# A change to a kernel

A Trainium2 kernel in raw Bass. Each change is traced through the code before it is run; then its result is given, and at the end why.

## The inputs

From the reference program:

~~~python
D_MODEL = 1024
BATCH = 1
SEQ = 512
DEPTH = 1
CHUNK = 64
Q_BLOCK = 128
EPS = 1e-6
NEG_INF = -1e30
N_ATTN_HEADS = 8
HEAD_DIM = D_MODEL // (2 * N_ATTN_HEADS)
V_HEAD_DIM = 2 * HEAD_DIM
QK_WIDTH = N_ATTN_HEADS * 2 * HEAD_DIM
ATTN_WIDTH = N_ATTN_HEADS * V_HEAD_DIM
D_RNN = (5 * D_MODEL) // 4
RNN_BLOCK = 64
N_RNN_BLOCKS = D_RNN // RNN_BLOCK
CONV_WIDTH = 4
RG_C = 8.0
N_BRANCH = 2
IN_SPLITS = (QK_WIDTH, 2 * QK_WIDTH, 2 * QK_WIDTH + ATTN_WIDTH,
             2 * QK_WIDTH + ATTN_WIDTH + D_RNN, 2 * QK_WIDTH + ATTN_WIDTH + 2 * D_RNN)
IN_COLS = 2 * QK_WIDTH + ATTN_WIDTH + 2 * D_RNN + N_BRANCH * D_MODEL
PEER_HEADS = 8
PEER_N_KEYS = 128
PEER_N_EXPERTS = PEER_N_KEYS ** 2
PEER_QDIM = 256
PEER_HALF = PEER_QDIM // 2
PEER_TOPK = 16
PEER_BLOCK = 128
MEM_LEN = 256
HEAD_DIM_2 = 64
ATTN_WIDTH_2 = D_MODEL // 2
N_Q_HEADS = ATTN_WIDTH_2 // HEAD_DIM_2
N_KV_HEADS = N_Q_HEADS // 4
Q_PER_KV = N_Q_HEADS // N_KV_HEADS
WINDOW = 128
BLOCK = 128
def setup_inputs(seed=0):
    out = dict(first_inputs(seed))
    for name, value in second_inputs(seed + 1).items():
        if name != "x":
            out[name + "_2"] = value
    return out
def setup_inputs(seed=0):
    import zlib
    import numpy as np
    out = dict(_drawn_inputs(seed))
    spreads = {}
    factors = {'b_gate': 4.836,
     'q_norm_g': 3.118,
     'k_norm_g': 2.879,
     'lambda_k2': 5.692,
     'subln_g': 2.781,
     'b_rg_a': 8.0,
     'b_rg_x': 8.0,
     'g_ffn1_2': 2.948,
     'g_mix_2': 3.229,
     'g_q_2': 8.0,
     'g_k_2': 8.0,
     'sinks_2': 200.0,
     'b_dw_2': 17.972,
     'g_conv_ln_2': 17.658,
     'b_conv_ln_2': 44.163,
     'g_mem_2': 8.0,
     'g_mq_2': 8.0,
     'g_mk_2': 8.0,
     'g_ffn2_2': 3.291}
    for name, (base, spread) in spreads.items():
        noise = np.random.default_rng([zlib.crc32(name.encode()), seed]).standard_normal(out[name].shape)
        drawn = base * np.exp(spread * noise) if base else spread * noise
        out[name] = jnp.asarray(drawn.astype(out[name].dtype))
    for name, factor in factors.items():
        out[name] = (out[name] * factor).astype(out[name].dtype)
    return out
~~~

## The kernel

This version passes the check below. Parts that the changes do not touch are left out, as marked.

~~~python
from contextlib import ExitStack
import concourse.bass as bass
from concourse import mybir
F32 = mybir.dt.float32
F32R = mybir.dt.float32r
BF16 = mybir.dt.bfloat16
U32 = mybir.dt.uint32
I32 = mybir.dt.int32
ALU = mybir.AluOpType
ACT = mybir.ActivationFunctionType
AX_X = mybir.AxisListType.X
T = 512
# ... lines 13 to 28 left out
    return at
NP = _cols()
C_ID, C_ONE, C_BLK, C_IOTA, C_PERM, C_MASK2, C_MASK1, C_INVF, C_EPS, C_EPS2, C_HPI, NC_ = (
    0, 128, 256, 384, 512, 640, 896, 960, 961, 962, 963, 964)
FG = [(0, 8), (8, 8), (16, 6)]
# ... lines 34 to 40 stand in the diff
        if c < 10:
            u += [("w_in", x + c + i, 1024) for i in range(2) for x in (24, 34)]
        if 0 < c < 8:
            u += [("w_in", 50 + c + i, 1024) for i in range(2)]
        if c == 10:
# ... lines 46 to 57 left out
    for step in peer_order():
        if step[0] == "pq":
            u += [("w_pq", 2 * step[1] + step[2], 1024)] + [("w_pq", 1, 1024)] * (step[1:] == (0, 0))
        elif step[0] == "sk":
# ... lines 62 to 80 left out
    def __init__(self, sem, step=1):
        self.sem, self.step, self.n, self.at = sem, step, 0, {}
    def up(self, *names):
        self.n += self.step
        for name in names:
            self.at[name] = self.n
        return self.sem
class Blank:
    def then_inc(self, sem, n):
        return self
# ... lines 91 to 99 left out
    def wait_ge(self, signal, name):
        counting = not self.eng
        v = name if isinstance(name, int) else signal.at.get(name, 0) if counting else signal.at[name]
        if v > self.seen.get(id(signal), 0) and not counting:
            self.seen[id(signal)] = v
            self.eng.wait_ge(signal.sem, v)
# ... lines 106 to 110 left out
def f(ap):
    return ap.bitcast(F32)
# ... lines 113 to 169 left out
def peer_order():
    out, s = [], 0
    def u(n):
        nonlocal s
# ... lines 174 to 194 stand in the diff
    for q in range(128):
        out.append(("g", q))
        if q < 126:
            out.append(("rows", q + 2))
# ... lines 199 to 204 left out
def mixer_order():
    out, queries, mem, held, bank, before, at = [], set(), set(), set(), {}, {0: "ug", 1: "u"}, 0
    state = {"scores": -1}
    def take(x):
# ... lines 209 to 213 left out
        held.add(b)
        bank[x] = (b, before[b])
        before[b] = x
# ... lines 217 to 219 left out
        for part in "abc":
# ... lines 221 to 301 left out
def build(nc, a, out):
    with ExitStack() as ctx:
        signals = []
        def signal(name, step=1):
# ... lines 306 to 338 left out
        bank = [pb_t[:, 512 * i:512 * i + 512] for i in range(8)]
# ... lines 340 to 346 left out
        ident, ones, blk, iota = cst(C_ID, 128), cst(C_ONE, 128), cst(C_BLK, 128), cst(C_IOTA, 128)
        perm, invf, eps, eps2, hpi = cst(C_PERM, 128), cst(C_INVF, 1), cst(C_EPS, 1), cst(C_EPS2, 1), cst(C_HPI, 1)
        def cut(ap, n, w=512):
            return [ap[:, w * k:w * k + w] for k in range(n)]
        X = cut(X_t, 8)
        Hh, Hl = cut(H_t, 8), cut(H_t[:, 4096:8192], 8)
        scr = cut(scr_t, 10)
        pad = cut(pad_t, 2, 544)
        ST = ST_t[:, :]
# ... lines 356 to 363 left out
        def whi(j, o=0, n=None):
            return whl_t[:, j % NW * 2048 + o:j % NW * 2048 + o + (n or units[j][2])]
        def wlo(j, o=0, n=None):
            return whi(j, 1024 + o, n or units[j][2])
        def low(j):
            return pool_lo if pool_makes_low(units[j]) else w_lo, ("low", j)
        prod, act, dve, pool = signal("pe_products"), signal("act_results"), signal("dve_results"), signal("pool_results")
# ... lines 371 to 397 left out
        gh, gl, first_q = oh, ol, (sum_sq, one_sq)
        o_root = [scr[8]] * 7 + [scr[7]]
        mh, ml = cut(S_t[:, 8192:12288], 8), cut(S_t[:, 12288:16384], 8)
        qh, ql = [region(15360, 512), region(14336, 512)], [region(15872, 512), region(14848, 512)]
        vals = sm_t[:, 0:128].rearrange("p (c b k) -> p c b k", c=2, b=4)
        idxf = sm_t[:, 128:256].rearrange("p (c b k) -> p c b k", c=2, b=4)
        idxu = su_t[:, 0:128].rearrange("p (c b k) -> p c b k", c=2, b=4)
        posu, pt = su_t[:, 128:192], su_t[:, 192:256]
        I1, I2, TS = scr[0], scr[1], scr[2]
        I1v, I2v, TSv = (z.rearrange("p (b h k) -> p b h k", b=4, h=8) for z in (I1, I2, TS))
        hot1 = [cos_t[:, 384 * i:384 * i + 384] for i in range(2)]
        hot2 = [hot_t[:, 544 * i:544 * i + 512] for i in range(2)]
        share = cut(share_t, 2, 1024)
# ... lines 411 to 416 stand in the diff
            return f(high_t[:, k:k + 1])
        def low_share(k):
            return lows[k // 256][:, k % 256:k % 256 + 1]
        def ga(p):
# ... lines 421 to 463 left out
        def tensor(eng, e):
            q = Waits(eng, units)
            def triple(o, lh, ll, h, l, start, stop):
                e.matmul(o, lh, h, start=start, stop=False, skip_group_check=True)
                e.matmul(o, lh, l, start=False, stop=False, skip_group_check=True)
                return e.matmul(o, ll, h, start=False, stop=stop, skip_group_check=True)
            def linear(j, o, hh, hl, ready, done, ks=range(8), kk=8, n=T, start=True, stop=True):
                q.wait_ge(*low(j))
                for k in ks:
                    q.wait_ge(dve, ready[k])
                    c = slice(128 * k, 128 * k + 128)
                    last = triple(o[:, 0:n], whi(j)[:, c], wlo(j)[:, c], hh[k], hl[k],
                                  start and k == 0, stop and k == kk - 1)
                if k == kk - 1:
                    last.then_inc(prod.up(("w", j), done), 1)
            def two(j, outs, hh, hl, ready, done, tag=None):
                for k in range(8):
                    if k == 4 and tag:
                        sum_of(tag)
                    q.wait_ge(dve, ready[k])
                    c = slice(128 * k, 128 * k + 128)
                    for i in range(2):
                        q.wait_ge(*low(j + i))
                        last = triple(outs[i], whi(j + i)[:, c], wlo(j + i)[:, c], hh[k], hl[k], k == 0, k == 7)
                        if k == 7:
                            last.then_inc(prod.up(("w", j + i), done[i]), 1)
# ... lines 490 to 507 left out
            def rnn_products(pair):
                for c in pair:
# ... lines 510 to 517 left out
                    triple(bank[b], whi(j, 0, 128), wlo(j, 0, 128), cvh[c % 4], cvl[c % 4], True, True).then_inc(
# ... lines 519 to 521 left out
                    triple(bank[b + 1], whi(j, 128, 128), wlo(j, 128, 128), cvh[c % 4], cvl[c % 4], True, True).then_inc(
# ... lines 523 to 656 left out
            def merge():
                for m in range(8):
                    if m < 2:
                        q.wait_ge(act, ("exp", 30))
                    else:
                        q.wait_ge(dve, ("bra", m - 2))
# ... lines 663 to 672 left out
            def experts():
                q.wait_ge(act, ("o_sq", 7))
                h2 = [("h", "2", k) for k in range(8)]
                ju = None
                for step in choice:
                    what = step[0]
                    if what == "u":
                        i, k = step[1] // 8, step[1] % 8
                        if k == 0:
                            ju = q.unit("pu", i)
# ... lines 683 to 686 left out
                        linear(ju, bank[i % 2], Hh, Hl, h2, ("u", i), (k,))
                    elif what == "pq":
                        h, c = step[1:]
                        n = 2 * h + c
                        j = q.unit("w_pq", n)
                        if n == 0:
# ... lines 693 to 718 stand in the diff
                            c = slice(128 * b, 128 * b + 128)
                            last = e.transpose(bank[6][:, c], (I1, I2, TS)[z][:, c], ident)
                        last.then_inc(prod.up(("over", z)), 1)
                    elif what == "g":
                        n = step[1]
                        b = gbank[n % 3]
# ... lines 725 to 730 stand in the diff
                                            start=True, stop=True, skip_group_check=True)
                        last.then_inc(prod.up(("g", n)), 1)
                for g in range(16):
                    w = wac[g % 2]
                    for half in range(2):
                        for p in range(4):
# ... lines 737 to 739 left out
                            for i in range(2):
                                for d in range(4):
# ... lines 742 to 749 left out
                                    last = triple(bank[m], whi(j, 512 * i + 128 * d, 128), wlo(j, 512 * i + 128 * d, 128),
# ... lines 751 to 940 left out
        def scalar(eng, e):
# ... lines 942 to 952 left out
            def copy(o, x):
                return e.activation(o, x, ACT.Copy)
            def split(upto):
                while hi_done[0] < min(upto, len(units)):
# ... lines 957 to 959 left out
                    copy(whi(j), raw(j)).then_inc(w_hi.up(), 1)
                    hi_done[0] += 1
            def weights(name, i):
                split(q.unit(name, i) + NW - 1)
# ... lines 964 to 972 left out
            def norm(tag, xs, landed, sq, r, b, hi, mid=lambda: None, free=()):
# ... lines 974 to 978 left out
                for k in range(8):
# ... lines 980 to 982 left out
                    copy(hi[k], sq[k]).then_inc(act.up(("hhi", tag, k)), 1)
# ... lines 984 to 990 left out
            def rnn_gates(pair):
# ... lines 992 to 1010 left out
                for c in pair:
# ... lines 1012 to 1015 left out
                    copy(rh[c], rlf[c]).then_inc(act.up(("rnn_hi", c)), 1)
            def recurrence():
# ... lines 1018 to 1023 left out
                for c in range(0, 10, 2):
                    for d in (c, c + 1):
# ... lines 1026 to 1031 left out
                        copy(pad[i][:, 32:544], bank[i]).then_inc(act.up(("xr_raw", d)), 1)
# ... lines 1033 to 1035 left out
                        copy(cvh[d % 4], rhf[d]).then_inc(act.up(("conv_hi", d)), 1)
# ... lines 1037 to 1054 left out
            def first_attention():
                for step in attention:
# ... lines 1057 to 1069 left out
                    elif what == "v0":
# ... lines 1071 to 1079 left out
                        copy(qk[i][0], qkf[i][1]).then_inc(act.up(("q_hi", h)), 1)
                        q.wait_ge(dve, ("k_scaled", h))
                        copy(qk[i][2], qkf[i][3]).then_inc(act.up(("k_hi", h)), 1)
                    elif what == "vraw":
# ... lines 1084 to 1086 left out
                        copy(vvf[i][1], bank[0]).then_inc(act.up(("v_raw", h)), 1)
                        for o in step[2]:
                            q.wait_ge(dve, ("o_scaled", o))
                            copy(oh[o], olf[o]).then_inc(act.up(("o_hi", o)), 1)
                    elif what == "rows":
                        q.wait_ge(prod, ("rows", h))
                        copy(vv[i][0], bank[0]).then_inc(act.up(("v_hi", h)), 1)
                    elif what == "g1":
# ... lines 1095 to 1097 left out
                        copy(scr[9], bank[1]).then_inc(act.up(("gate_raw", h)), 1)
# ... lines 1099 to 1111 left out
                    elif what == "turn":
# ... lines 1113 to 1117 left out
                        copy(dts[n % 2][0][:, 0:keys], tbank[:, 0:keys]).then_inc(act.up(("turn_hi", n)), 1)
# ... lines 1119 to 1123 left out
                    elif what == "last":
# ... lines 1125 to 1127 left out
                        for o in step[1]:
                            q.wait_ge(dve, ("o_scaled", o))
                            copy(oh[o], olf[o]).then_inc(act.up(("o_hi", o)), 1)
            def merge():
                for m in range(8):
# ... lines 1133 to 1138 left out
                    copy(mh[m], s).then_inc(act.up(("merged_hi", m)), 1)
                for m in range(10):
                    if m < 8:
                        weights("w_out", m)
                    if m > 1:
                        gained("2", m - 2, ("x", "1", m - 2), "norm2_g", gh)
            def experts():
                norm("2", X, None, scr, scr[8], bank[7], Hh, lambda: split(unit_at["w_pq", 0] + NW - 1))
                for step in choice:
                    what = step[0]
                    if what == "u":
                        i, k = step[1] // 8, step[1] % 8
                        if k == 0:
                            weights("pu", i)
                        if k == 7:
                            q.wait_ge(prod, ("u", i))
                            if i > 2:
                                q.wait_ge(spilled[i % 3], ("act", i - 3))
                            run(ACT.Gelu_apprx_tanh, scr[7 + i % 3], bank[i % 2]).then_inc(act.up(("acts", i)), 1)
# ... lines 1158 to 1165 stand in the diff
                                q.wait_ge(prod, ("out", 7))
                                copy(qh[c], first_q[c]).then_inc(act.up(("pq_hi", c)), 1)
# ... lines 1168 to 1174 stand in the diff
                        q.wait_ge(dve, "shifted")
                        run(ACT.Exp, TS, TS).then_inc(act.up("shares"), 1)
                    elif step == ("over", 2):
                        q.wait_ge(prod, ("over", 2))
                        copy(high_t[:, :], bank[6]).then_inc(act.up("share_hi"), 1)
                    elif what == "rows":
                        n = step[1]
                        if n > 1:
# ... lines 1183 to 1192 stand in the diff
                acts(0)
                for g in range(16):
                    for half in range(2):
                        for p in range(4):
# ... lines 1197 to 1199 left out
                            elif half and g == 15:
                                gained("3", p, ("pv", 15, p), "g_ffn1_2", Hh)
                for k in range(4, 8):
                    gained("3", k, ("pv", 15, k), "g_ffn1_2", Hh)
            def acts(g, ps=range(4)):
                for p in ps:
# ... lines 1206 to 1211 left out
                    copy(wac[g % 2][0][:, 1024 * p:1024 * p + 1024], ga(n)[1]).then_inc(act.up(("wact_hi", n)), 1)
            def ffn(tag):
                f_ = "1" if tag == "3" else "2"
                beside = before_mixer() if tag == "3" else iter(())
                for gi in range(4):
                    for i in range(FG[gi][0], sum(FG[gi])) if gi < 3 else ():
# ... lines 1218 to 1227 left out
                        copy(hid(i)[0], s).then_inc(act.up(("hid_hi", tag, i)), 1)
# ... lines 1229 to 1245 left out
            def mixer():
# ... lines 1247 to 1255 left out
                for c in range(2):
                    q.wait_ge(prod, ("mem", 2 + c))
                    copy(mvlf[c], bank[4 + c][:, 0:256]).then_inc(act.up(("mv_raw", c)), 1)
# ... lines 1259 to 1264 left out
                copy(vlf, bank[1]).then_inc(act.up("v2_raw"), 1)
                root(("k2_ln", "k2_r"), bank[0], scr[8], 64, "ks2")
                for c in range(2):
# ... lines 1268 to 1272 left out
                    if c == 0:
                        q.wait_ge(dve, "k2_turned")
                        copy(kh, klf).then_inc(act.up("k2_hi"), 1)
                        q.wait_ge(prod, "v2_rows")
                        copy(vh, bank[0]).then_inc(act.up("v2_hi"), 1)
                for step in mixing:
# ... lines 1279 to 1295 left out
                    elif what == "qparts":
                        i = step[1]
                        q.wait_ge(dve, ("mq_turned", i) if i < 4 else ("mq_scaled", i))
                        copy(qd[i % 2][0], qdf[i % 2][1]).then_inc(act.up(("mq_hi", i)), 1)
# ... lines 1300 to 1303 left out
                    elif what == "mparts":
                        c = step[1]
                        q.wait_ge(dve, ("mk_scaled", c))
                        copy(mkh[c], mklf[c]).then_inc(act.up(("mk_hi", c)), 1)
                        q.wait_ge(prod, ("mr", c))
                        copy(mvh[c], bank[mixbank["mr", c][0]][:, 0:256]).then_inc(act.up(("mv_hi", c)), 1)
# ... lines 1310 to 1315 left out
                    elif what == "cend":
                        for c in range(2):
# ... lines 1318 to 1320 left out
                            copy(yh[4 + c], ylf[4 + c]).then_inc(act.up(("y_hi", 4 + c)), 1)
# ... lines 1322 to 1343 left out
                    elif what == "values":
# ... lines 1345 to 1348 left out
                        copy(ylf[row][64:128, t], obank[64:128, o + 128:o + 256]).then_inc(act.up(("mixed", n)), 1)
                        if n % 4 == 3:
                            q.wait_ge(act, ("mixed", n))
                            copy(yh[row], ylf[row]).then_inc(act.up(("y_hi", row)), 1)
# ... lines 1353 to 1364 left out
        def vector(eng, e):
            q, lo_done = Waits(eng, units), [0]
            def then(inst, *names):
                inst.then_inc(dve.up(*names), 1)
                q.wait_ge(dve, dve.n)
            def tt(o, x, y, op):
                return e.tensor_tensor(o, x, y, op)
            def ts(o, x, s1, op0, s2=None, op1=None):
                if op1 is None:
                    return e.tensor_scalar(o, x, s1, None, op0)
                return e.tensor_scalar(o, x, s1, s2, op0, op1)
            def stt(o, x, s, y, op0, op1):
                return e.scalar_tensor_tensor(out=o, in0=x, scalar=s, in1=y, op0=op0, op1=op1)
            def split(upto):
                while lo_done[0] < min(upto, len(units)):
# ... lines 1380 to 1384 left out
                    tt(wlo(j), raw(j), f(whi(j)), ALU.subtract).then_inc(w_lo.up(("low", j)), 1)
            def weights(name, i):
                split(q.unit(name, i) + NW - 1)
            def gained(tag, k, gain, hi, lo, done):
                q.wait_ge(act, ("ghi", tag, k))
                stt(lo[k], X[k], prm(gain, k), f(hi[k]), ALU.mult, ALU.subtract).then_inc(dve.up(done), 1)
            def norm(tag, xs, gains, sq, r, hi, lo, mid=lambda: None):
                mid()
                for k in range(9):
                    if k < 8:
                        q.wait_ge(act, ("rstd", tag))
                        stt(sq[k], xs[k], gains[k], r, ALU.mult, ALU.mult).then_inc(dve.up(("scaled", tag, k)), 1)
                    if k:
                        q.wait_ge(act, ("hhi", tag, k - 1))
                        tt(lo[k - 1], sq[k - 1], f(hi[k - 1]), ALU.subtract).then_inc(dve.up(("h", tag, k - 1)), 1)
            def gains(name):
                return [prm(name, k) for k in range(8)]
            def scalars():
# ... lines 1403 to 1407 left out
                e.tensor_reduce(sm_t[:, 1:2], sm_t[:, 192:256], AX_X, ALU.add).then_inc(dve.up("lambda_sums"), 1)
# ... lines 1409 to 1425 left out
                ts(nsp, sq[3], -8.0, ALU.mult).then_inc(dve.up("softplus"), 1)
            def conv4(c):
# ... lines 1428 to 1432 left out
                stt(cv, pad[i][:, 29:541], w[0], cv, ALU.mult, ALU.add).then_inc(dve.up(("conv", c)), 1)
                q.wait_ge(act, ("conv_hi", c))
                tt(cvl[c % 4], cv, f(cvh[c % 4]), ALU.subtract).then_inc(dve.up(("conv_parts", c)), 1)
            def rnn_gates(pair):
# ... lines 1437 to 1441 left out
                for c in pair:
                    m = scr[3 * (c % 2) + 2]
                    q.wait_ge(act, ("decay2", c))
                    stt(m, rhf[c], 1.0, m, ALU.add, ALU.mult).then_inc(dve.up(("mult2", c)), 1)
# ... lines 1446 to 1452 left out
                for c in pair:
                    q.wait_ge(act, ("rnn_hi", c))
                    tt(rl[c], rlf[c], f(rh[c]), ALU.subtract).then_inc(dve.up(("rnn", c)), 1)
# ... lines 1456 to 1495 left out
            def scaled_o(heads):
                for o in heads:
# ... lines 1498 to 1500 left out
                    tt(ol[o], olf[o], f(oh[o]), ALU.subtract).then_inc(dve.up(("o", o)), 1)
            def largest(n, banks, keys, sink=None):
# ... lines 1503 to 1505 left out
                if sink is None:
                    ts(nm, mx, -0.125, ALU.mult).then_inc(dve.up(("max", n)), 1)
                else:
                    then(stt(mx, mx, 0.125, sink, ALU.mult, ALU.max))
                    ts(nm, mx, -1.0, ALU.mult).then_inc(dve.up(("mmax", n)), 1)
            def first_attention():
                for step in attention:
# ... lines 1513 to 1516 left out
                    if what == "v0":
# ... lines 1518 to 1522 left out
                        tt(qk[i][1], qkf[i][1], f(qk[i][0]), ALU.subtract).then_inc(dve.up(("q", h)), 1)
                        q.wait_ge(act, ("k_hi", h))
                        tt(qk[i][3], qkf[i][3], f(qk[i][2]), ALU.subtract).then_inc(dve.up(("k", h)), 1)
                    elif what == "vraw":
                        scaled_o(step[2])
                    elif what == "rows":
                        q.wait_ge(act, ("v_hi", h))
                        tt(vv[i][1], bank[0], f(vv[i][0]), ALU.subtract).then_inc(dve.up(("v", h)), 1)
# ... lines 1531 to 1534 left out
                    elif what == "weigh":
# ... lines 1536 to 1543 left out
                        stt(p0, p0, rc[:, 0:1], p1, ALU.mult, ALU.add).then_inc(dve.up(("weigh", n)), 1)
                    elif what == "turn":
# ... lines 1546 to 1548 left out
                        tt(dts[n % 2][1][:, 0:keys], tbank[:, 0:keys], f(dts[n % 2][0][:, 0:keys]), ALU.subtract).then_inc(
# ... lines 1550 to 1552 left out
            def merge():
                for m in range(8):
# ... lines 1555 to 1557 left out
                    q.wait_ge(prod, ("bra", m))
                    then(tt(s, bank[2 + m % 2], s, ALU.mult), ("bra", m))
                    tt(s, s, X[m], ALU.add).then_inc(dve.up(("sum", m)), 1)
                    q.wait_ge(act, ("merged_hi", m))
                    tt(ml[m], s, f(mh[m]), ALU.subtract).then_inc(dve.up(("merged", m)), 1)
                for m in range(8):
# ... lines 1564 to 1566 left out
                    tt(X[m], X[m], bank[m % 2], ALU.add).then_inc(dve.up(("x", "1", m)), 1)
                    if m > 1:
                        gained("2", m - 2, "norm2_g", gh, gl, ("g", "2", m - 2))
                for k in (6, 7):
                    gained("2", k, "norm2_g", gh, gl, ("g", "2", k))
            cand = ST[:, 0:1024].rearrange("p (b i j) -> p b i j", b=4, i=16)
            eq = ST[:, 2048:3072].rearrange("p (b k a) -> p b k a", b=4, k=16)
            eq3 = ST[:, 2048:3072].rearrange("p (q a) -> p q a", q=64)
            sc2, pf2 = ST[:, 3072:3200], ST[:, 3200:3264]
            def best16(v, ix, x, spare, *names):
                then(e.max(v[:, 0:8], x))
                then(e.max_index(ix[:, 0:8], v[:, 0:8], x))
                then(e.match_replace(spare, v[:, 0:8], x, -3.0e38))
                then(e.max(v[:, 8:16], spare))
                then(e.max_index(ix[:, 8:16], v[:, 8:16], spare), *names)
            def experts():
                norm("2", X, gains("norm2_g"), scr, scr[8], Hh, Hl)
                q.wait_ge(prod, ("out", 7))
                for step in choice:
                    what = step[0]
                    if what == "u":
                        if step[1] % 8 == 0:
                            weights("pu", step[1] // 8)
# ... lines 1590 to 1614 stand in the diff
                        s1 = vals[:, 0, :, :].unsqueeze(3).to_broadcast([128, 4, 16, 16])
                        s2 = vals[:, 1, :, :].unsqueeze(2).to_broadcast([128, 4, 16, 16])
                        for b in range(4):
                            then(tt(cand[:, b], s1[:, b], s2[:, b], ALU.add))
                        for b in range(2):
                            best16(TSv[:, b, h, :], posu[:, 16 * b:16 * b + 16], ST[:, 256 * b:256 * b + 256],
                                   ST[:, 1024 + 256 * b:1280 + 256 * b])
                    elif what == "best":
                        h = step[1]
                        for b in range(2, 4):
                            best16(TSv[:, b, h, :], posu[:, 16 * b:16 * b + 16], ST[:, 256 * b:256 * b + 256],
                                   ST[:, 1024 + 256 * b:1280 + 256 * b])
                    elif what == "pick":
                        h, c = step[1:]
                        it = iota[:, 0:16].unsqueeze(1).to_broadcast([128, 64, 16])
                        if c == 0:
                            then(ts(pt, posu, 4, ALU.logical_shift_right))
                        else:
                            then(ts(pt, posu, 15, ALU.bitwise_and))
                        then(e.tensor_copy(pf2, pt))
# ... lines 1635 to 1641 stand in the diff
                        then(e.tensor_reduce(mxs, t3, AX_X, ALU.max))
                        tt(t3, t3, wide, ALU.subtract).then_inc(dve.up("shifted"), 1)
                        q.wait_ge(act, "shares")
                        then(e.tensor_reduce(mxs, t3, AX_X, ALU.add))
                        then(e.reciprocal(mxs, mxs))
                        then(tt(t3, t3, wide, ALU.mult), "soft")
                    elif what == "over":
                        z = step[1]
                        q.wait_ge(prod, ("over", z))
                        if z < 2:
                            then(e.tensor_copy((I1, I2)[z], bank[6]), ("over", z))
                        else:
                            q.wait_ge(act, "share_hi")
                            for i in range(2):
                                last = tt(lows[i], bank[6][:, 256 * i:256 * i + 256], f(high_t[:, 256 * i:256 * i + 256]), ALU.subtract)
                            then(last, ("over", 2))
# ... lines 1658 to 1669 stand in the diff
                        g = n % 16
                        q.wait_ge(prod, ("g", n))
                        if g == 0 and n > 31:
                            q.wait_ge(g_out[n // 16 % 2], ("g", n // 16 - 2))
                        b = 512 * gbank[n % 3]
                        e.tensor_reduce(stage[n // 16 % 2][:, :, 4 * g:4 * g + 4].rearrange("p i u -> p u i"),
                                        pb_t[:, b:b + 1024].rearrange("p (u e i) -> p u i e", u=4, e=2), AX_X, ALU.add
                                        ).then_inc(dve.up(("put", n)), 1)
                acts(0)
                for g in range(16):
                    for half in range(2):
                        for p in range(4):
# ... lines 1682 to 1684 left out
                            elif half and g == 15:
                                gained("3", p, "g_ffn1_2", Hh, Hl, ("h", "3", p))
                        for d in range(4):
                            m = 4 * half + d
                            q.wait_ge(prod, ("pv", g, m))
                            tt(X[m], X[m], bank[m], ALU.add).then_inc(dve.up(("pv", g, m)), 1)
# ... lines 1691 to 1693 left out
            def acts(g, ps=range(4)):
                for p in ps:
# ... lines 1696 to 1701 left out
                    tt(wac[g % 2][1][:, c], y, f(wac[g % 2][0][:, c]), ALU.subtract).then_inc(dve.up(("wact", g, p)), 1)
            def ffn(tag):
                f_ = "1" if tag == "3" else "2"
                beside = before_mixer() if tag == "3" else iter(())
                for gi in range(4):
                    for i in range(FG[gi][0], sum(FG[gi])) if gi < 3 else ():
# ... lines 1708 to 1710 left out
                        q.wait_ge(act, ("rstd", tag))
# ... lines 1712 to 1719 left out
                        tt(hid(i)[1], s, f(hid(i)[0]), ALU.subtract).then_inc(dve.up(("hid", tag, i)), 1)
                    if gi:
                        for m in range(8):
                            weights("wd" + f_, (gi - 1) * 8 + m)
                            q.wait_ge(prod, ("down", tag, gi, m))
                            stt(X[m], bank[down_bank(gi, m)], 0.5, X[m], ALU.mult, ALU.add).then_inc(
# ... lines 1726 to 1747 left out
            def mixer():
# ... lines 1749 to 1755 left out
                for c in range(2):
# ... lines 1757 to 1764 left out
                    if c == 0:
# ... lines 1766 to 1768 left out
                        tt(kl, klf, f(kh), ALU.subtract).then_inc(dve.up("k2"), 1)
                        q.wait_ge(act, "v2_hi")
                        tt(vl, bank[0], f(vh), ALU.subtract).then_inc(dve.up("v2"), 1)
                for step in mixing:
# ... lines 1773 to 1784 left out
                    elif what == "qparts":
                        i = step[1]
                        q.wait_ge(act, ("mq_hi", i))
                        tt(qd[i % 2][1], qdf[i % 2][1], f(qd[i % 2][0]), ALU.subtract).then_inc(dve.up(("mq", i)), 1)
                    elif what == "mparts":
# ... lines 1790 to 1794 left out
                        tt(mkl[c], mklf[c], f(mkh[c]), ALU.subtract).then_inc(dve.up(("mk", c)), 1)
                        q.wait_ge(act, ("mv_hi", c))
                        tt(mvl[c], bank[mixbank["mr", c][0]][:, 0:256], f(mvh[c]), ALU.subtract).then_inc(dve.up(("mv", c)), 1)
                    elif what == "c0":
                        q.wait_ge(prod, ("mem", 3))
                        ts(ylf[4], pad[0][:, 32:544], wd2[0][30], ALU.mult, prm("b_dw_2", 0), ALU.add).then_inc(dve.up("c0"), 1)
                    elif what == "cj":
                        j = step[1]
                        q.wait_ge(dve, ("cv", j - 1) if j else "c0")
                        stt(ylf[4], pad[0][:, 2 + j:514 + j], wd2[0][j], ylf[4], ALU.mult, ALU.add).then_inc(
                            dve.up(("cv", j)), 1)
                    elif what == "ccentre":
                        q.wait_ge(prod, "csum1")
                        for c in range(2):
                            stt(ylf[4 + c], bank[mixbank["cs1"][0]], -1.0 / 256, ylf[4 + c], ALU.mult, ALU.add).then_inc(
                                dve.up(("c_centre", c)), 1)
                    elif what == "cend":
                        for c in range(2):
# ... lines 1813 to 1816 left out
                            tt(yl[4 + c], ylf[4 + c], f(yh[4 + c]), ALU.subtract).then_inc(dve.up(("y", 4 + c)), 1)
                    elif what == "scores":
# ... lines 1819 to 1826 left out
                        if largest_ is None:
                            ts(nm, mx, -0.125, ALU.mult).then_inc(dve.up(("mmax", n)), 1)
                        else:
                            then(stt(mx, mx, 0.125, largest_, ALU.mult, ALU.max))
                            then(ts(nm, mx, -1.0, ALU.mult), ("mmax", n))
                            tt(sink, largest_, nm, ALU.add).then_inc(dve.up(("sinks", n)), 1)
# ... lines 1833 to 1846 left out
                    elif what == "turn":
# ... lines 1848 to 1852 left out
                        tt(d[1], t[0], f(d[0]), ALU.subtract).then_inc(dve.up(("mturned", n)), 1)
                    elif what == "values" and step[1] % 4 == 3:
                        row = mix_row(step[1])
                        q.wait_ge(act, ("y_hi", row))
                        tt(yl[row], ylf[row], f(yh[row]), ALU.subtract).then_inc(dve.up(("y", row)), 1)
                for m in range(8):
                    weights("w_out2", m)
                    q.wait_ge(prod, ("out2", m))
                    tt(X[m], X[m], bank[m % 2], ALU.add).then_inc(dve.up(("x", "4", m)), 1)
# ... lines 1862 to 1865 left out
            def by_position(x, b, turned, sin_done, done):
# ... lines 1867 to 1871 left out
                tt(x, x, s, ALU.add).then_inc(dve.up(done), 1)
# ... lines 1873 to 1879 left out
        def gpsimd(eng, e):
            q, lo_done = Waits(eng, units), [0]
            def split(upto):
                while lo_done[0] < min(upto, len(units)):
                    j = lo_done[0]
                    lo_done[0] += 1
                    if pool_makes_low(units[j]):
                        q.wait_ge(w_hi, j + 1)
                        e.tensor_tensor(wlo(j), raw(j), f(whi(j)), ALU.subtract).then_inc(pool_lo.up(("low", j)), 1)
            def experts():
                for step in choice:
                    what = step[0]
                    if what == "pq":
                        split(unit_at["w_pq", 2 * step[1] + step[2]] + NW - 1)
                    elif what == "u" and step[1] % 8 == 0:
# ... lines 1895 to 1907 stand in the diff
                    q.wait_ge(pool, pool.n)
                    e.tensor_tensor(one_sq if k else sum_sq, x, x, ALU.mult).then_inc(pool.up(), 1)
                    if k:
                        q.wait_ge(pool, pool.n)
                        e.tensor_tensor(sum_sq, sum_sq, one_sq, ALU.add).then_inc(
# ... lines 1913 to 1924 left out
            e.tensor_scalar(y, pad[1][:, 32:544], wd2[1][30], prm("b_dw_2", 1), ALU.mult, ALU.add).then_inc(pool.up(), 1)
            for j in range(30):
                z = scr[6 + j % 2]
                e.tensor_scalar(z, pad[1][:, 2 + j:514 + j], wd2[1][j], 0.0, ALU.mult, ALU.add).then_inc(pool.up(), 1)
                q.wait_ge(pool, pool.n)
                e.tensor_tensor(y, y, z, ALU.add).then_inc(pool.up(("cv", j)), 1)
# ... lines 1931 to 1941 left out
            def weights(name, i):
                load(q.unit(name, i) + NW - 1 + NRAW)
# ... lines 1944 to 2147 left out
    d["w_pq"] = tiles(z["w_peer_q"][0])
# ... lines 2149 to 2213 left out
~~~

## The check

Each version is built for the chip and then run in the instruction-level simulator with its race detector on. The run must end, and the outputs must be finite and agree with the reference within bounds. A version can fail by a data race, a semaphore race, a deadlock, NaN or inf, wrong values, a read of memory that it has not written, or a refusal by the build. The simulator fills memory that was never written with NaN and refuses most reads of bytes that still belong to an earlier tile.

## Change 1, to the kernel above

~~~diff
--- before.py
+++ after.py
@@ -34,7 +34,7 @@
 EARLY = 0
 def pool_makes_low(unit):
     name, i, _ = unit
-    return name == "w_pq" or name == "pu" and (i < 48 or i < 120 and i % 4 == 0)
+    return name == "w_pq" and i > 1 or name == "pu" and (2 < i < 46 or i < 116 and i % 2 == 0)
 def unit_order():
     u = []
     for c in range(0, 12, 2):
@@ -174,21 +174,31 @@
         for _ in range(min(n, 1024 - s)):
             out.append(("u", s))
             s += 1
+    out.append(("pq", 0, 0))
+    u(16)
+    out.append(("sk", 0, 0))
+    u(3)
+    out.append(("sk", 0, 1))
+    u(3)
     for h in range(8):
         for c in range(2):
-            if (h, c) != (0, 1):
-                out.append(("pq", h, c))
-            u(16 if h == 0 else 7 if c else 10)
-            out.append(("sk", h, c))
-            u(8 if h == 0 else 5 if c else 3)
-        for step in (("cand", h), ("best", h), ("pick", h, 0), ("pick", h, 1)):
+            if h < 7:
+                out.append(("pq", h + 1, c))
+            u(1)
+            out.append(("top", h, c))
+            u(2)
+            if h < 7:
+                out.append(("sk", h + 1, c))
+        for i, step in enumerate((("cand", h), ("best", h), ("pick", h, 0), ("pick", h, 1))):
             out.append(step)
-            u(6)
-    out.append(("soft",))
-    u(34)
-    for z in range(3):
+            u(10 - i % 2)
+    for z in range(2):
         out.append(("over", z))
         u(6)
+    out.append(("soft",))
+    u(20)
+    out.append(("over", 2))
+    u(10)
     left = 8 * (128 - s // 8 - 11)
     for q in range(2):
         out.append(("rows", q))
@@ -411,6 +421,7 @@
         lows = [cos_t[:, 768:1024], sm_t[:, 0:256]]
         stage = [ST[:, 8192 * i:8192 * i + 8192].rearrange("p (i t) -> p i t", i=128) for i in range(2)]
         gbank = [4, 6, 2]
+        pq_bank, sk_bank = (2, 6), (3, 7)
         def hot_share(n, u, part):
             return share[n % 2][:, 256 * u + 128 * part:256 * u + 128 * part + 128]
         def high_share(k):
@@ -693,26 +704,28 @@
                             q.unit("w_pq", 1)
                             q.wait_ge(dve, ("bra", 6))
                             q.wait_ge(dve, ("turned", 31))
-                            two(j, (bank[2], bank[6]), gh, gl, [("g", "2", k) for k in range(8)], (("pq", 0), ("pq", 1)), "2")
+                            two(j, (bank[pq_bank[0]], bank[pq_bank[1]]), gh, gl, [("g", "2", k) for k in range(8)], (("pq", 0), ("pq", 1)), "2")
                         else:
-                            q.wait_ge(dve, ("pq", n - 1))
-                            linear(j, bank[2], Hh, Hl, h2, ("pq", n))
+                            q.wait_ge(dve, ("pq", n - 2))
+                            linear(j, bank[pq_bank[c]], Hh, Hl, h2, ("pq", n))
                     elif what == "sk":
                         h, c = step[1:]
                         n = 2 * h + c
                         j = q.unit("sk", n)
                         q.wait_ge(*low(j))
                         q.wait_ge(dve, ("pq", n))
-                        q.wait_ge(dve, ("top", n - 1) if n else ("bra", 7))
+                        q.wait_ge(dve, ("top", n - 2) if n > 1 else ("bra", 7))
+                        if n == 1:
+                            q.wait_ge(act, ("rstd", "2"))
                         for b in range(4):
                             t = slice(128 * b, 128 * b + 128)
-                            last = triple(bank[3][:, t], qh[c][:, t], ql[c][:, t], whi(j), wlo(j), True, True)
+                            last = triple(bank[sk_bank[c]][:, t], qh[c][:, t], ql[c][:, t], whi(j), wlo(j), True, True)
                         last.then_inc(prod.up(("w", j), ("sk", n)), 1)
                     elif what == "over":
                         z = step[1]
                         if z == 0:
                             q.wait_ge(act, ("rstd", "2"))
-                        q.wait_ge(dve, "soft")
+                        q.wait_ge(dve, ("pick", 7, z) if z < 2 else "soft")
                         if z:
                             q.wait_ge(dve, ("over", z - 1))
                         for b in range(4):
@@ -725,6 +738,7 @@
                         q.wait_ge(dve, ("put", n - 3) if n > 2 else ("top", 15))
                         q.wait_ge(dve, ("hot2", n))
                         q.wait_ge(act, ("share", n))
+                        q.wait_ge(pool, ("share", n))
                         for u in range(4):
                             last = e.matmul(bank[b + u // 2][:, 256 * (u % 2):256 * (u % 2) + 256],
                                             hot2[n % 2][:, 128 * u:128 * u + 128], share[n % 2][:, 256 * u:256 * u + 256],
@@ -1158,8 +1172,8 @@
                     elif what == "pq":
                         h, c = step[1:]
                         n = 2 * h + c
-                        weights("w_pq", n)
                         if n == 0:
+                            weights("w_pq", 0)
                             weights("w_pq", 1)
                             for c in range(2):
                                 q.wait_ge(dve, ("pq_raw", c))
@@ -1168,7 +1182,8 @@
                             continue
                         q.wait_ge(prod, ("pq", n))
                         q.wait_ge(prod, ("sk", n - 2))
-                        copy(qh[c], bank[2]).then_inc(act.up(("pq_hi", n)), 1)
+                        copy(qh[c], bank[pq_bank[c]]).then_inc(act.up(("pq_hi", n)), 1)
+                        weights("w_pq", n)
                     elif what == "sk":
                         weights("sk", 2 * step[1] + step[2])
                     elif what == "soft":
@@ -1183,10 +1198,10 @@
                             q.wait_ge(prod, ("g", n - 2))
                         else:
                             q.wait_ge(dve, ("over", 2))
-                        q.wait_ge(pool, ("hot1", n))
+                        q.wait_ge(dve, ("hot1", n))
                         q.wait_ge(act, "share_hi")
                         for u in range(3):
-                            for part in range(2):
+                            for part in range(u // 2, 2):
                                 s = (high_share, low_share)[part](4 * n + u)
                                 last = e.activation(hot_share(n, u, part), hot1[n % 2][:, 128 * u:128 * u + 128], ACT.Copy, scale=s)
                         last.then_inc(act.up(("share", n)), 1)
@@ -1590,25 +1605,29 @@
                     elif what == "pq":
                         h, c = step[1:]
                         n = 2 * h + c
-                        weights("w_pq", n)
                         if n == 0:
+                            weights("w_pq", 0)
                             weights("w_pq", 1)
                             for c in range(2):
                                 q.wait_ge(prod, ("pq", c))
-                                tt(first_q[c], bank[(2, 6)[c]], scr[8], ALU.mult).then_inc(dve.up(("pq_raw", c)), 1)
+                                tt(first_q[c], bank[pq_bank[c]], scr[8], ALU.mult).then_inc(dve.up(("pq_raw", c)), 1)
                             for c in range(2):
                                 q.wait_ge(act, ("pq_hi", c))
                                 tt(ql[c], first_q[c], f(qh[c]), ALU.subtract).then_inc(dve.up(("pq", c)), 1)
                             continue
                         q.wait_ge(act, ("pq_hi", n))
-                        tt(ql[c], bank[2], f(qh[c]), ALU.subtract).then_inc(dve.up(("pq", n)), 1)
+                        tt(ql[c], bank[pq_bank[c]], f(qh[c]), ALU.subtract).then_inc(dve.up(("pq", n)), 1)
+                        weights("w_pq", n)
                     elif what == "sk":
                         h, c = step[1:]
                         n = 2 * h + c
                         weights("sk", n)
+                    elif what == "top":
+                        h, c = step[1:]
+                        n = 2 * h + c
                         q.wait_ge(prod, ("sk", n))
                         for b in range(4):
-                            best16(vals[:, c, b, :], idxu[:, c, b, :], bank[3][:, 128 * b:128 * b + 128], sc2, ("top", n))
+                            best16(vals[:, c, b, :], idxu[:, c, b, :], bank[sk_bank[c]][:, 128 * b:128 * b + 128], sc2, ("top", n))
                     elif what == "cand":
                         h = step[1]
                         then(e.tensor_copy(idxf, idxu))
@@ -1635,7 +1654,7 @@
                         then(tt(eq3, it, pf2.unsqueeze(2).to_broadcast([128, 64, 16]), ALU.is_equal))
                         for b in range(4):
                             then(tt(eq[:, b], eq[:, b], idxf[:, c, b, :].unsqueeze(1).to_broadcast([128, 16, 16]), ALU.mult))
-                        then(e.tensor_reduce((I1v, I2v)[c][:, :, h, :], eq, AX_X, ALU.add))
+                        then(e.tensor_reduce((I1v, I2v)[c][:, :, h, :], eq, AX_X, ALU.add), ("pick", h, c))
                     elif what == "soft":
                         t3, mxs = TS.rearrange("p (g k) -> p g k", k=16), sm_t[:, 0:32]
                         wide = mxs.unsqueeze(2).to_broadcast([128, 32, 16])
@@ -1658,12 +1677,14 @@
                     elif what == "rows":
                         n = step[1]
                         if n > 1:
+                            q.wait_ge(act, ("share", n - 2))
+                        tt(hot1[n % 2].rearrange("p (u i) -> p u i", u=3), iota.unsqueeze(1).to_broadcast([128, 3, 128]),
+                           I1[:, 4 * n:4 * n + 3].unsqueeze(2).to_broadcast([128, 3, 128]), ALU.is_equal).then_inc(
+                            dve.up(("hot1", n)), 1)
+                        if n > 1:
                             q.wait_ge(prod, ("g", n - 2))
                         tt(hot2[n % 2].rearrange("p (u i) -> p u i", u=4), iota.unsqueeze(1).to_broadcast([128, 4, 128]),
-                           I2[:, 4 * n:4 * n + 4].unsqueeze(2).to_broadcast([128, 4, 128]), ALU.is_equal)
-                        k = 4 * n + 3
-                        ts(hot_share(n, 3, 0), iota, I1[:, k:k + 1], ALU.is_equal, high_share(k), ALU.mult)
-                        ts(hot_share(n, 3, 1), iota, I1[:, k:k + 1], ALU.is_equal, low_share(k), ALU.mult).then_inc(
+                           I2[:, 4 * n:4 * n + 4].unsqueeze(2).to_broadcast([128, 4, 128]), ALU.is_equal).then_inc(
                             dve.up(("hot2", n)), 1)
                     elif what == "put":
                         n = step[1]
@@ -1895,13 +1916,14 @@
                         split(unit_at["pu", step[1] // 8] + NW - 1)
                     elif what == "rows":
                         n = step[1]
-                        q.wait_ge(dve, ("over", 1))
+                        q.wait_ge(dve, ("over", 2))
                         if n > 1:
-                            q.wait_ge(act, ("share", n - 2))
-                        for u in range(3):
-                            last = e.tensor_scalar(hot1[n % 2][:, 128 * u:128 * u + 128], iota,
-                                                   I1[:, 4 * n + u:4 * n + u + 1], None, ALU.is_equal)
-                        last.then_inc(pool.up(("hot1", n)), 1)
+                            q.wait_ge(prod, ("g", n - 2))
+                        for u, part in ((2, 0), (3, 0), (3, 1)):
+                            k = 4 * n + u
+                            last = e.tensor_scalar(hot_share(n, u, part), iota, I1[:, k:k + 1],
+                                                   (high_share, low_share)[part](k), ALU.is_equal, ALU.mult)
+                        last.then_inc(pool.up(("share", n)), 1)
             def squares(tag, xs, ready):
                 for k, x in enumerate(xs):
                     q.wait_ge(*ready(k))
~~~

### Trace

1. Hunks, in order.
   - `pool_makes_low`: which engine makes the low half of a weight unit.
   - `peer_order`: step order, a new "top" step, "over" 0 and 1 before "soft".
   - `pq_bank, sk_bank = (2, 6), (3, 7)`: PSUM banks by c.
   - PE: pq and sk waits move from n-1 to n-2; "over" waits on ("pick",7,z); "g" adds `pool ("share", n)`.
   - ACT: the qh copy reads `pq_bank[c]`, `weights("w_pq", n)` moves after it; "rows" waits on dve hot1 and writes five of the eight share slices.
   - DVE: pq banks, "top" split from "sk", the "pick" name, hot1 built here, share slices removed.
   - Pool: hot1 removed, three share slices added.

2. Order by hand. pq(0,0); u 0-15; sk0; u 16-18; sk1; u 19-21; then h=0: pq2, u22, top0, u23-24, sk2, pq3, u25, top1, u26-27, sk3, cand, u28-37, best, u38-46, pick 0, u47-56, pick 1, u57-65. Each head takes 6+38 = 44, so head h starts at 22+44h and the loop ends at s=374. "over" 0 and 1 bring 386, "soft" 406, "over" 2 416. `left = 8 * (128 - 52 - 11)` = 520, positive and a whole number of units. Step (0,1) is absent, as before the change, but `[("w_pq", 1, 1024)] * (step[1:] == (0, 0))` still adds unit w_pq 1, and the n == 0 branches of PE, ACT and DVE take it. For h=7, `if h < 7` stops pq 16 and sk 16.

3. Banks 2 and 6. Can pq n overwrite a bank still read? PE waits `dve ("pq", n - 2)`. That increment comes from the ql subtract, issued after `act ("pq_hi", n)` for n > 1, so both readers are done. For n=2 and 3 the awaited events are pq 0 and 1, which follow pq_raw, the reader of the bank. Closed. SBUF side: ACT overwrites qh[c] after `prod ("sk", n - 2)`; ql follows through pq_hi. Closed.

4. Banks 3 and 7. sk n waits `top n-2`; best16 raises the name for each b, and `up` leaves the value of b=3, the last. sk0 keeps ("bra", 7). Bank 7 was the sum bank of norm "2" (`scr[8], bank[7], Hh`), and sk1 waits `act ("rstd", "2")`. The sum itself is issued by `sum_of(tag)` inside `two` at k == 4, ahead of sk1 on PE, so no cycle. The other earlier uses of bank 7 are in left-out lines, but the norm already had to be ordered after them. Each `triple` opens and closes its 128 columns before the next one in the bank, so clearing written bits loses no partial sum (the Trainium skill, PSUM: `first_mm` clears bits, not data).

5. DVE data between heads. top(h,0) and top(h,1) both precede cand(h); top(h+1) follows pick(h,1). So vals and idxu hold head h when cand copies idxu and adds the candidates. pick reads idxf. All are ordered by `then` waits. Closed.

6. Does the tighter interleaving deadlock the weight ring? `split(upto)` stops before upto, so `weights` at unit j reaches j+NW-2, whose slot held j-2. Near h=0 the units run pu2, sk1, w_pq2, pu3 (u24), sk2, w_pq3, sk3, pu4 (u32).
   - ACT at w_pq2 needs pu2 finished, at u23: PE gets there from pq2 without a DVE or ACT result of this step. Good.
   - ACT at sk2 needs w_pq2 finished: already so.
   - ACT at w_pq3 needs pu3, finished at u31, behind sk3 on PE. sk3 needs dve pq 3 and top 1. The qh copy now stands before `weights`, so pq_hi 3 is out; DVE likewise signals pq 3 before its split.
   - DVE then splits to w_pq3+NW-2. With NW = 4 that is pu4, made by Pool (2 < 4 < 46), so DVE does not stop and reaches top1. sk3 runs, u28-31 run, pu3 retires.
   - With NW = 3 the slot of sk3 would be pu3's and the ring would lock.
   The value of NW is in left-out lines. From NW = 4 upward the order closes.

7. An odd head: h=1 starts at 66 inside pu8 (64-71). Units: pu8, w_pq4, sk4, w_pq5, sk5, pu9. ACT at sk4 needs pu8 finished at u71; between lie only pq5 (needs dve pq 3 and w_pq5, reached at w_pq4 when NW = 4) and u69-71. DVE may wait at sk4 for the hi half of sk5, released by the same u71; top3 comes later, and only sk5, after u71, needs it. Closed. Middle and late heads repeat the two residues, 22+44h mod 8 = 6 or 2; the last w_pq steps stand near pu36, under 46, so Pool still makes the following pu.

8. Pool lows. At u16 (pu2) Pool reaches w_pq2; at pq2 it reaches sk2, so pu3 is covered; at u24 it reaches w_pq3; at pq4, w_pq5. No low needs a Pool call made later than its use. Units pu0-2 and w_pq 0,1 fall to DVE, whose split runs the complement; PE's `low(j)` picks the semaphore by the same function.

9. over/soft. over 0 waits pick(7,0), over 1 pick(7,1): I1 and I2 have all heads. Their transposes end before DVE's copy back (`prod ("over", z)`). over 2 waits "soft" and ("over", 1). Bank 6 was last read as pq 15, before pick on DVE. soft uses sm_t[:, 0:32] after the last vals read; lows[1] overwrites it only at over 2, after soft. Closed.

10. rows n. DVE writes hot1[n%2] after `act ("share", n - 2)`, its only reader now; hot1 is 3·128 = 384 columns and clear of lows at 768. hot2 waits `prod ("g", n - 2)`. ACT's slices: u0 both, u1 both, u2 part 1. Pool's: (2,0), (3,0), (3,1). Together eight, none twice. PE waits for act, pool and dve names before g n.

11. Pool's new operands. share[n%2]: Pool waits `prod ("g", n - 2)`. high_t is written by ACT: DVE's over 2 waits "share_hi", and Pool waits over 2. I1 comes from over 0, lows from over 2. All are SBUF, so the ban on PSUM does not bite. Two pointer scalars already occur on this engine in `wd2[1][30], prm("b_dw_2", 1)`, and is_equal ran there too. Each Pool read across cores? Inputs come from other engines behind semaphores, so the Trainium skill's warning about consecutive Pool instructions does not apply.

12. Does `last.then_inc` cover three Pool writes? The skill calls GPSIMD strict FIFO per Q7 core, with completion joined over all eight, so an earlier share of each core precedes its last. The removed loop had the same shape, with disjoint outputs. Closed. At n=127, g 127 waits Pool's share 127, and DVE's put 127 waits g 127, so later DVE users of scr[0] come after Pool's reads of I1.

13. gbank: g0-2 wait top 15, covering banks 3 and 7; bank 6 after over 2 is covered by hot2, behind over 2 on DVE. Pool, ACT, DVE and PE all take rows n and g n in the same order, and each wait names n or n-2, so no cycle.

14. Weighing. No race, missing write or illegal operand appears. The riskiest new access is Pool writing share slices beside ACT; `q.wait_ge(prod, ("g", n - 2))` and `q.wait_ge(pool, ("share", n))` close it. The remaining risk is a ring deadlock if NW is under 4, which no printed line shows. The forecast is a pass.

Verdict before the run: it passes the check (chance of passing: 79 in 100).

### Result

The version passed the check. It also gave the right result on a Trainium2 chip.

## Why change 1 passed

A near version deadlocked:

~~~text
DeadlockException: Deadlock detected!
simulate(): machine quiescent with 34 timeline(s) still parked — deadlock:
  core 0 I-11647: parked on SemWait { wait: SyncWait { sync_type: semaphore, id: 104, ant_name: Some("weight_high_parts"), wait_mode: sem_ge_imm, wait_value: Some(116), wait_reg: None }, receive_overhead_ns: 35 }
  core 0 I-15879: parked on SemWait { wait: SyncWait { sync_type: semaphore, id: 102, ant_name: Some("dve_results"), wait_mode: sem_ge_imm, wait_value: Some(529), wait_reg: None }, receive_overhead_ns: 12 }
[cut]
~~~

From that version to this one:

~~~diff
--- before.py
+++ after.py
@@ -1173,6 +1173,6 @@
                         h, c = step[1:]
                         n = 2 * h + c
-                        weights("w_pq", n)
                         if n == 0:
+                            weights("w_pq", 0)
                             weights("w_pq", 1)
                             for c in range(2):
@@ -1184,4 +1184,5 @@
                         q.wait_ge(prod, ("sk", n - 2))
                         copy(qh[c], bank[pq_bank[c]]).then_inc(act.up(("pq_hi", n)), 1)
+                        weights("w_pq", n)
                     elif what == "sk":
                         weights("sk", 2 * step[1] + step[2])
@@ -1605,6 +1606,6 @@
                         h, c = step[1:]
                         n = 2 * h + c
-                        weights("w_pq", n)
                         if n == 0:
+                            weights("w_pq", 0)
                             weights("w_pq", 1)
                             for c in range(2):
@@ -1617,4 +1618,5 @@
                         q.wait_ge(act, ("pq_hi", n))
                         tt(ql[c], bank[pq_bank[c]], f(qh[c]), ALU.subtract).then_inc(dve.up(("pq", n)), 1)
+                        weights("w_pq", n)
                     elif what == "sk":
                         h, c = step[1:]
~~~

The easiest place to break is query product 3, counted from 0, on ACT. `split` runs up to unit j+NW-2, whose slot held unit j-2, so `weights("w_pq", 3)` must wait for that unit's products. The order there is pu3, sk2, w_pq3, so the unit is pu3, which ends at u31.

On PE, sk3 stands before u28 to u31 and waits for `("pq", n)`. DVE raises that after `q.wait_ge(act, ("pq_hi", n))`. In the near version `weights("w_pq", n)` preceded the copy that raises pq_hi. ACT therefore waited for pu3, PE for pq 3, and DVE for pq_hi 3: a cycle.

Here `copy(qh[c], bank[pq_bank[c]])` comes first, so sk3 and then u28 to u31 can run. DVE's matching move lets pq 3 go out before its own `weights`.

The message fits. An instruction parked on "weight_high_parts" at 116 needs a high half that ACT has not made, likely Pool's wait for a later low. The one parked on "dve_results" at 529 is likely PE's sk3. The message names neither engine nor step. Whether ACT's move alone would suffice is not run. The rule comes from the code: in-order queues and the weight ring.

The trace in hindsight. The forecast was right. Step 6 decided it: it found that w_pq3 needs pu3, "finished at u31, behind sk3 on PE", and that "The qh copy now stands before `weights`, so pq_hi 3 is out". That is the cycle of the near version, opened. Two details are false and harmless. Step 8 says that pu0 to pu2 fall to DVE, but `i < 116 and i % 2 == 0` also takes 0 and 2, so Pool makes pu0 and pu2 and DVE only pu1. With NW at 4 or more, Pool's calls at pq 0 and u8 reach those two units before their use, and PE's `low(j)` follows the same function. Step 13 says that each wait names n or n-2, but PE's g n also waits for `("put", n - 3)`; that points further back and makes no cycle. Step 6's "From NW = 4 upward" was worked through only for 4. The recount agrees: 44 u steps a head, 374 after the loop, 416 after over 2, 520 left.

Steps 6 to 8 rested on the value of NW and on the slot-release wait, both in left-out lines. The result settles the open doubt of step 14: the ring does not lock, so by step 6's own argument NW is not 3. Step 4 left the earlier uses of bank 7 to left-out lines; the race detector reported none.

To carry over. When product steps are interleaved more tightly over a shared weight ring, check for each engine whether it refills a slot before or after raising the result that PE needs to finish that slot's old unit.
